# A change to a kernel

A Trainium2 kernel in raw Bass. Each change is traced through the code before it is run; then its result is given, and at the end why.

## The inputs

From the reference program:

~~~python
D_MODEL = 1024
BATCH = 1
SEQ = 256
DEPTH = 2
CHUNK = 64
N_MIXERS = 2
POOL_WINDOWS = (2, 4, 8, 16)
POOL_GROUPS = len(POOL_WINDOWS)
POOL_GW = D_MODEL // POOL_GROUPS
N_HEADS = 16
HEAD_DIM = D_MODEL // N_HEADS
LEFT_CHUNKS = 8
BAND_CHUNKS = LEFT_CHUNKS + 1
BAND = BAND_CHUNKS * CHUNK
REL_CLIP = 256
D_FF = 2816
CONV_W = 3
N_A = (DEPTH + 1) // 2
N_B = DEPTH // 2
EPS = 1e-6
DEPTH_2 = 1
RET_HEADS = 8
RET_DK = 64
RET_DV = 128
RET_CHUNK = 128
ROPE_BASE = 10000.0
SB_HEADS = 8
SB_DH = 64
SB_BLOCK = 128
PEER_HEADS = 8
N_KEYS = 128
N_EXPERTS = N_KEYS * N_KEYS
PEER_TOPK = 16
PEER_DKEY = 256
PEER_CHUNK = 128
RET_QK = RET_HEADS * RET_DK
RET_V = RET_HEADS * RET_DV
SB_W = SB_HEADS * SB_DH
IN_SIZES = (RET_QK, RET_QK, RET_V, RET_V, SB_W, SB_W, SB_W, D_MODEL, D_MODEL)
IN_WIDTH = sum(IN_SIZES)
_drawn_inputs = setup_inputs
def setup_inputs(seed=0):
    out = dict(first_inputs(seed))
    for name, value in second_inputs(seed + 1).items():
        if name != "x":
            out[name + "_2"] = value
    return out
def setup_inputs(seed=0):
    import zlib
    import numpy as np
    out = dict(_drawn_inputs(seed))
    spreads = {}
    factors = {'attn_q_norm': 8.0,
     'attn_k_norm': 8.0,
     'attn_rel_bias': 3.495,
     'ffn_conv_b': 3.16,
     'norm_attn_2': 3.824,
     'ret_q_norm_2': 7.126,
     'ret_k_norm_2': 7.228,
     'ret_group_norm_2': 20.917,
     'sb_q_norm_2': 32.76,
     'sb_k_norm_2': 30.467,
     'norm_ffn_2': 28.128}
    for name, (base, spread) in spreads.items():
        noise = np.random.default_rng([zlib.crc32(name.encode()), seed]).standard_normal(out[name].shape)
        drawn = base * np.exp(spread * noise) if base else spread * noise
        out[name] = __import__('jax').numpy.asarray(drawn.astype(out[name].dtype))
    for name, factor in factors.items():
        out[name] = (out[name] * factor).astype(out[name].dtype)
    return out
~~~

## The kernel

This version passes the check below. Parts that the changes do not touch are left out, as marked.

~~~python
import math
from contextlib import ExitStack
import numpy as np
import concourse.bass as bass
from concourse import mybir
F = mybir.dt.float32
R = mybir.dt.float32r
U32 = mybir.dt.uint32
B16 = mybir.dt.bfloat16
ALU = mybir.AluOpType
ACT = mybir.ActivationFunctionType
AX = mybir.AxisListType.X
T = 256
D = 1024
KD = D // 128
# ... lines 16 to 30 left out
    NPAR += _w
CCOL = {}
# ... lines 33 to 39 stand in the diff
def _order():
    names = [("pool", 0), ("pool", 1)]
# ... lines 42 to 75 left out
AT = {name: b for b, name in enumerate(ORDER)}
# ... lines 77 to 80 left out
ATT, MIX, PQ, UP, WP = AT["qk", 8], AT["sqk", 0], AT["pq", 0], AT["u", 0], AT["w", 0]
DIRECT = set(range(UP, WP))
_ring = [b for b in range(N_BLOCKS) if b not in OWN and b not in DIRECT]
RING = {b: q % NSPLIT for q, b in enumerate(_ring)}
AFTER = {b: _ring[q - NSPLIT] if q >= NSPLIT else None for q, b in enumerate(_ring)}
AFTER.update((ENTRY[r] + i, ENTRY[r - 1] + i if r > 1 else None) for r in range(1, 6) for i in range(2))
NSP = 64
ND = T - NSP
# ... lines 89 to 96 stand in the diff
SPARE = {WP: 0, WP + 1: 1}
def turn(b):
    return b if b < WP else b - len(SPARE)
# ... lines 100 to 113 left out
NAT_BANK = [(4, 5), (6, 7), (4, 5), (6, 7), (4, 5), (6, 7), (4, 5), (4, 5)]
NAT_LAST = [3, 7, 11, 15, 3, 7, 19, 27]
NTR_BANK = [(0, 1), (2, 3), (2, 3), (6, 7), (0, 1), (2, 3), (4, 5), (2, 3)]
# ... lines 117 to 125 left out
VT_SLOT = {21: 0, 22: 1, 25: 2, 27: 3}
STICK_SLOT = {12: (0, 1), 20: (2, 3)}
# ... lines 128 to 148 stand in the diff
    return sum(at + 2 <= c for at in QUAD)
def mixer_bank(i):
    return (6, 7)[i] if i < 2 else 4 + (i - 2) % 3
def made_at(b, end):
    return {end - 3: (b + 2, b + 3), end - 2: (b + 3, b + 4)}.get(b, (b + 2,))
def c128(i):
    return slice(128 * i, 128 * i + 128)
# ... lines 156 to 162 stand in the diff
KEYS_DONE = (1 + 5 * 24, 1 + 5 * 32)
KEY_SETS = (*range(16, 20), *range(24, 28), *range(20, 24), *range(28, 32))
def build(nc, wall, par, con, xt, rel, keys, utab, out):
    ctx = ExitStack()
    with ctx:
        def sb(name, shape, dt=F, where=None):
            return (where or ctx).enter_context(nc.sbuf_tensor(name, shape, dt))
        def sem(name):
            return ctx.enter_context(nc.semaphore(name))
        XT = sb("XT", [128, KD, T])
# ... lines 173 to 178 left out
        bank = [ctx.enter_context(nc.psum_tensor(f"ps{i}", [128, 512], F)) for i in range(8)]
# ... lines 180 to 183 left out
        def acc(m, first=0):
            return bank[first + m // 2][:, (m % 2) * T:(m % 2) * T + T]
        def con_at(name, rows=128):
            o, n = CCOL[name]
            return con[0:rows, o:o + n]
# ... lines 189 to 204 left out
        with ExitStack() as ph:
# ... lines 206 to 209 left out
            MX, NM, SE, RC = (sb(n, [128, 32], F, ph) for n in ("MX", "NM", "SE", "RC"))
# ... lines 211 to 232 left out
        with ExitStack() as ph:
# ... lines 234 to 236 left out
            RB = sb("RB", [128, 4, T], B16, ph)
            RB3 = sb("RB3", [128, T], F, ph)
# ... lines 239 to 241 left out
            GT_ = sb("GT_", [128, 2, T], F, ph)
            GG = sb("GG", [128, NGG, 448], R, ph)
            UB, VB = sb("UB", [128, NGET, D], F, ph), sb("VB", [128, NGET, D], F, ph)
            XS, YS = sb("XS", [128, D], F, ph), sb("YS", [128, D], F, ph)
# ... lines 246 to 254 stand in the diff
        OH2 = OH2[:, :, :].rearrange("p s (w i t) -> p s w i t", w=2, t=2)
        top = 128 * ND
        def scratch(m, n):
            nonlocal top
            top -= m * n
            return BIG[:, top:top + m * n].rearrange("p (m n) -> p m n", n=n)
# ... lines 261 to 267 left out
        CI, AB = scratch(8, 16).bitcast(U32), scratch(8, 16).bitcast(U32)
        IF = scratch(16, 16)
        CAND = [scratch(8, NCAND) for _ in range(2)]
        SMALL = scratch(1, 1440)[:, 0, :].bitcast(B16)
        OH, AF2, BF2 = SMALL[:, 0:2048], SMALL[:, 2048:2304], SMALL[:, 2304:2560]
# ... lines 273 to 279 stand in the diff
        d_x = [sem(f"d_x{i}") for i in range(4)]
        d_raw = [sem(f"d_raw{i}") for i in range(NRAW)]
        d_first = [sem(f"d_first{i}") for i in range(2)]
        d_tab = [sem(f"d_tab{i}") for i in range(4)]
        d_par, d_con, d_win, d_mid, d_iota, d_key, d_out = (sem(n) for n in (
            "d_par", "d_con", "d_win", "d_mid", "d_iota", "d_key", "d_out"))
        s_blk, s_hi, s_hip, s_lo, s_lop = (sem(n) for n in ("s_blk", "s_hi", "s_hip", "s_lo", "s_lop"))
        s_x, s_hh, s_hl, s_sq, s_sum, s_n1, s_ms, s_pw, s_iv, s_bc, s_rn, s_acc = (sem(n) for n in (
            "s_x", "s_hh", "s_hl", "s_sq", "s_sum", "s_n1", "s_ms", "s_pw", "s_iv", "s_bc", "s_rn", "s_acc"))
        s_const, s_bs, s_xb, s_pn, s_pm = (sem(n) for n in ("s_const", "s_bs", "s_xb", "s_pn", "s_pm"))
        s_v0, s_a1, s_v1, s_cv, s_silu, s_srn, s_v3, s_gh, s_gl = (sem(n) for n in (
            "s_v0", "s_a1", "s_v1", "s_cv", "s_silu", "s_srn", "s_v3", "s_gh", "s_gl"))
        s_ev, s_evn, s_hsum, s_hms, s_hpow, s_hinv, s_htr, s_hrt, s_hsel, s_hfin = (sem(n) for n in (
            "s_ev", "s_evn", "s_hsum", "s_hms", "s_hpow", "s_hinv", "s_htr", "s_hrt", "s_hsel", "s_hfin"))
        s_em, s_nsq, s_nq, s_nred, s_nms, s_npw, s_niv, s_nsc, s_nt, s_nev = (sem(n) for n in (
            "s_em", "s_nsq", "s_nq", "s_nred", "s_nms", "s_npw", "s_niv", "s_nsc", "s_nt", "s_nev"))
        s_mb, s_sco, s_bia, s_max, s_neg, s_exp, s_rec, s_ptr, s_pt, s_pv, s_an, s_at, s_ah, s_al = (sem(n) for n in (
            "s_mb", "s_sco", "s_bia", "s_max", "s_neg", "s_exp", "s_rec", "s_ptr", "s_pt", "s_pv", "s_an", "s_at", "s_ah",
            "s_al"))
        s_z, s_zc, s_zb, s_zx, s_zl, s_zn, s_zs, s_zt, s_za, s_ze, s_zv, s_sbh, s_sbl = (sem(n) for n in (
            "s_z", "s_zc", "s_zb", "s_zx", "s_zl", "s_zn", "s_zs", "s_zt", "s_za", "s_ze", "s_zv", "s_sbh", "s_sbl"))
        s_tab, s_rc, s_rs, s_rr, s_u1, s_ud, s_u2, s_vsum, s_vcen, s_uc, s_uq, s_ug, s_rth, s_rtl = (sem(n) for n in (
            "s_tab", "s_rc", "s_rs", "s_rr", "s_u1", "s_ud", "s_u2", "s_vsum", "s_vcen", "s_uc", "s_uq", "s_ug", "s_rth", "s_rtl"))
        s_rgs, s_gas, s_gbs, s_sbm, s_rp = (sem(n) for n in ("s_rgs", "s_gas", "s_gbs", "s_sbm", "s_rp"))
        s_xin, s_xn, s_qt, s_scm, s_sc, s_route, s_gt, s_rtr = (sem(n) for n in (
            "s_xin", "s_xn", "s_qt", "s_scm", "s_sc", "s_route", "s_gt", "s_rtr"))
        s_cand = sem("s_cand")
        d_u, d_v = ([sem(f"{n}{i}") for i in range(NGET)] for n in ("d_u", "d_v"))
# ... lines 308 to 313 stand in the diff
            if b in OWN:
                return EH[:, OWN[b], :], EL[:, OWN[b], :]
            return WH[:, RING[b], :], WL[:, RING[b], :]
        def raw(b):
            if b in SPARE:
                i = 2048 * SPARE[b]
                return OHS[:, i:i + 2048].bitcast(F)
            return RAW[:, turn(b) % NRAW, :]
# ... lines 322 to 335 left out
        def low(eng, b):
# ... lines 337 to 339 left out
            ins = eng.tensor_tensor(wl, raw(b), wh.bitcast(F), ALU.subtract)
            ins.then_inc(s_lop if LOW[b][0] else s_lo, 1)
        def sync_program(sp):
# ... lines 343 to 347 left out
            for b in range(N_BLOCKS):
                if b in SPARE:
                    continue
                if b in (WP - 1, WP + 2):
                    first = WP + (b > WP)
# ... lines 353 to 358 left out
                if b == 1:
                    sp.dma_start(WIN[:, :, :], con_at("win").rearrange("p (g c) -> p g c", g=4)).then_inc(d_win, 16)
                if b == ATT + 5:
                    sp.wait_ge(s_x, 16)
                if ATT + 7 <= b < ATT + 23 and (b - ATT - 7) % 4 == 0:
                    g = (b - ATT - 7) // 4
                    sp.dma_start(B[:, 4 * g:4 * g + 4, :], rel[:, 4 * g:4 * g + 4, :]).then_inc(d_tab[g], 16)
                if b == MIX + 5:
                    sp.wait_ge(s_x, 32)
                    for name, t in (("mask", MASK), ("tri", TRI), ("ones", ONES)):
                        sp.dma_start(t[:, :], con_at(name)).then_inc(d_mid, 16)
                    for name, t in (("cos", CS), ("sin", SN)):
                        sp.dma_start(t[:, :, :], con_at(name).rearrange("p (t d) -> p t d", t=2)).then_inc(d_mid, 16)
                    sp.dma_start(SEL1[:, :], con_at("sel1", 8)[:, 0:256]).then_inc(d_mid, 16)
                if MIX + 14 <= b < MIX + 22 and (b - MIX) % 2 == 0:
                    m = (b - MIX - 14) // 2
                    o = CCOL["decay"][0] + 768 * m
                    sp.dma_start(DEC[:, 2 * m:2 * m + 2, :], con[:, o:o + 768].rearrange("p (h c) -> p h c", h=2)).then_inc(d_tab[m], 16)
# ... lines 377 to 382 stand in the diff
            sp.wait_ge(s_ys, 1)
            sp.dma_start(out[0, 0:NSP, :], YS[0:NSP, :]).then_inc(d_out, 16)
            sp.wait_ge(s_mlow, 3)
            sp.dma_start(out[1, :, 0:512], XO[:, 2, :]).then_inc(d_out, 16)
            sp.wait_ge(s_xo, 2)
            sp.dma_start(out[0, PAIRED, :].rearrange("t (k c) -> t k c", k=2), XO[0:NSP, 0:2, :]).then_inc(d_out, 16)
            sp.wait_ge(s_mlow, 4)
            sp.dma_start(out[1, :, 512:1024], XO[:, 3, :]).then_inc(d_out, 16)
            sp.wait_ge(d_out, 64)
        def pool_program(pool):
# ... lines 393 to 448 left out
            def candidates(t_):
                tv = TV[t_].rearrange("p (h s) k -> p h s k", s=2)
                pool.wait_ge(s_route, KEYS_DONE[t_])
                o = 0
                for a, n, w in LEVELS:
                    dst = CAND[t_][:, :, o:o + n * w].rearrange("p h (a b) -> p h a b", b=w)
                    ins = pool.tensor_tensor(dst, tv[:, :, 0, a:a + n].unsqueeze(3).to_broadcast([128, 8, n, w]),
# ... lines 456 to 467 stand in the diff
                                        ).then_inc(d_v[j % NGET], 16)
            rows_of_wall = wall.rearrange("b p k -> (b p) k")
            pool.memset(ZERO[:, :], 0.0).then_inc(s_zero, 1)
            pool.wait_ge(s_zero, 1)
            pool.memset(YS[NSP:128, :], 0.0).then_inc(s_zero, 1)
# ... lines 473 to 486 stand in the diff
                wait_place(act, b)
                act.activation(halves(b)[0], raw(b), ACT.Copy).then_inc(s_hi, 1)
            def enter(r):
                b0 = ENTRY[r]
                def square(m):
                    act.activation(SQN[:, m, :], XT[:, m, :], ACT.Square).then_inc(s_sq, 1)
                if r:
                    act.wait_ge(s_n1, r)
                for m in range(KD):
# ... lines 496 to 501 left out
                    act.activation(HH[:, m, :], XT[:, m, :], ACT.Identity, scale=par_col(GAIN[r], m)).then_inc(s_hh, 1)
# ... lines 503 to 584 left out
            def group_taken(g, dst, gain):
                for i in range(2):
                    act.wait_ge(s_nt, 2 * g + i + 1)
                    o, src = dst[:, 2 * i:2 * i + 2, :].rearrange("p k t -> p (k t)"), bank[NTR_BANK[g][i]][:, :]
# ... lines 589 to 592 left out
            def exps(m):
                act.wait_ge(s_neg, m + 1)
                for i, (lo, hi) in enumerate(SPANS):
                    for a in range(2):
                        c, h = 4 * m + 2 * i + a, 2 * m + a
                        act.activation(SS[:, h, lo:hi], SS[:, h, lo:hi], ACT.Exp, bias=NM[:, c:c + 1],
                                       accum_out=SE[:, c:c + 1]).then_inc(s_exp, 1)
# ... lines 600 to 668 left out
            for n in range(3, 71):
# ... lines 670 to 710 left out
                if n in RBR_SLOT:
# ... lines 712 to 715 left out
                    act.activation(MH[:, m % 3, :], RP[:, m % 2, :], ACT.Copy).then_inc(s_gh, 1)
            enter(5)
            def query(k):
                act.wait_ge(s_blk, PQ + k + 1)
                src = bank[6 if k == 2 else 4 + k if k < 2 else 4 + (k + 1) % 2]
                act.activation(QT[:, k, :], src[:, 0:T], ACT.Copy).then_inc(s_qt, 1)
            def scores_copied(q4):
                act.wait_ge(s_iv, 24)
                for t_ in range(2):
                    act.wait_ge(s_scm, 2 * q4 + t_ + 1)
                    act.activation(SC[t_][:, 4 * q4:4 * q4 + 4, :],
                                   bank[7 - t_][:, :].rearrange("p (a b) -> p a b", b=128), ACT.Identity,
                                   scale=SM[0][:, t_:t_ + 1]).then_inc(s_sc, 1)
            def gates_exp(t_):
                act.wait_ge(s_gt, 3 * t_ + 1)
                act.activation(GT, GT, ACT.Exp).then_inc(s_gt, 1)
            def gelu(c):
                n = tokens_before(c)
# ... lines 734 to 756 stand in the diff
            def residual_taken():
                act.wait_ge(s_xin, 1)
                for k in range(2):
                    act.activation(YS[0:NSP, 512 * k:512 * k + 512], bank[k][0:64, :], ACT.Copy).then_inc(s_xe, 1)
            def sparse_x_taken():
                act.wait_ge(s_xsp, 1)
                for k in range(2):
# ... lines 764 to 769 stand in the diff
                query(l - 1)
                if l == 4:
# ... lines 772 to 779 left out
            def activations_high(c):
                if c >= NGG:
                    act.wait_ge(s_blk, WP + c - NGG + 1)
# ... lines 783 to 789 stand in the diff
                if c:
                    gelu(c - 1)
                    if c == 1:
                        scores_copied(3)
                    if UP + c + 2 >= WP:
# ... lines 795 to 797 left out
                    for i in range(meets_before(c - 1), meets_before(c)):
                        met(i, c)
                    if c == 124:
# ... lines 801 to 808 stand in the diff
            gelu(127)
            activated(NSP // GROUP - 1)
            act.wait_ge(s_tmg, tmg_of(127) + 1)
            activations_high(2)
            for c in range(127):
# ... lines 814 to 817 left out
                if c == 122:
                    act.wait_ge(s_vs, NSP)
                    act.activation(XS[0:NSP, :], YS[NSP:128, :], ACT.Copy).then_inc(s_half, 1)
            for k in range(2):
                act.wait_ge(s_acc, 12 + k + 1)
                act.activation(UB[0:NSP, 0, 512 * k:512 * k + 512], bank[k][64:128, :], ACT.Copy).then_inc(s_mlow, 1)
# ... lines 824 to 827 left out
        def tensor_program(pe):
            def mm(o, l, r, start, stop):
                return pe.matmul(o, l, r, start=start, stop=stop, skip_group_check=True)
# ... lines 831 to 844 left out
            def block(b, o, hi=HH, lo=HL, per_k=None, done_k=None):
                wait_low(pe, b)
                project(b, o, hi, lo, KD, 0, per_k, done_k).then_inc(s_blk, 1)
# ... lines 848 to 854 stand in the diff
                wh, wl = halves(b)
                for m in range(KD):
                    if free is not None and m % 2 == 0:
                        free(m // 2)
                    ins = mm3(acc(m, at), wh[:, c128(m)], wl[:, c128(m)], hi, lo, first and m % 2 == 0, False)
# ... lines 860 to 918 left out
            def turned(o, x, start, stop):
                return pe.matmul(o, x, IDENT, start=start, stop=stop, is_transpose=True, skip_group_check=True)
# ... lines 921 to 1225 left out
            def key_scores(q4):
                pe.wait_ge(d_key, 16)
                pe.wait_ge(s_qt, 4 * q4 + 4)
                for t_ in range(2):
                    if q4 == 1:
                        pe.wait_ge(s_xs, 1 + t_)
                    elif q4:
                        pe.wait_ge(s_sc, 2 * q4 - 1 + t_)
                    elif t_ == 0:
                        pe.wait_ge(s_rn, 4)
                    for l in range(4 * q4, 4 * q4 + 4):
                        ins = mm(bank[7 - t_][:, c128(l % 4)], QT[:, l, c128(t_)], KEY[:, l % 2, :], True, True)
                    ins.then_inc(s_scm, 1)
            def route_turn(t_):
                pe.wait_ge(s_gt, 3 * t_ + 3)
                pe.wait_ge(s_sc, 8)
# ... lines 1242 to 1247 stand in the diff
                pe.wait_ge(s_pp, i + 1)
                if i >= 2:
                    pe.wait_ge(s_mc, i - 1)
# ... lines 1251 to 1264 left out
            for c in range(128):
                if c < 2:
                    pe.wait_ge(s_qt, 15 + c)
                else:
# ... lines 1269 to 1275 stand in the diff
                    route_turn(TURN_SLOT[c])
                if c - 1 in QUAD_AT:
# ... lines 1278 to 1296 left out
        def vector_program(dve):
            def tt(o, a, b, op):
                return dve.tensor_tensor(o, a, b, op)
            def stt(o, a, s, b, op0, op1):
                return dve.scalar_tensor_tensor(out=o, in0=a, scalar=s, in1=b, op0=op0, op1=op1)
# ... lines 1302 to 1419 left out
            def take(n, o, src):
# ... lines 1421 to 1540 left out
            def rotated(g, t_):
                i, src = g - 6, heads(bank[NAT_BANK[g][t_]][:, :])
# ... lines 1543 to 1682 left out
            nr = 0
            def done(ins):
                nonlocal nr
                nr += 1
                ins.then_inc(s_route, 1)
            def top16(src, work, vals, idx):
# ... lines 1689 to 1693 left out
                dve.wait_ge(s_route, nr)
                done(dve.max(vals[:, 8:16], work))
                dve.wait_ge(s_route, nr)
# ... lines 1697 to 1703 left out
            def by_twos(dst, src):
                return dve.tensor_copy(dst.rearrange("p (c t) -> p c t", t=2),
                                       src.rearrange("p h k -> p (h k)").unsqueeze(2).to_broadcast([128, 128, 2]))
            def keys_top(u):
# ... lines 1708 to 1721 stand in the diff
                    done(dve.tensor_copy(UPTO, IOTA[:, 0:16]))
                    done(dve.tensor_copy(BEGIN, STARTS))
                dve.wait_ge(s_route, nr)
                done(by_twos(AF2, CI))
# ... lines 1726 to 1729 left out
                dve.wait_ge(s_route, nr)
                done(tt(AB, FIFTEEN.unsqueeze(1).to_broadcast([128, 8, 16]), AB, ALU.logical_shift_right))
                dve.wait_ge(s_route, nr)
                done(tt(AB, CI, AB, ALU.bitwise_and))
# ... lines 1734 to 1749 stand in the diff
                dve.wait_ge(s_route, nr)
                done(dve.reciprocal(SMX, SMX))
                dve.wait_ge(s_route, nr)
                tt(GT, GT, SMX.unsqueeze(2).to_broadcast([128, 8, 16]), ALU.mult).then_inc(s_gt, 1)
            def rows(t_):
                cols = c128(t_)
# ... lines 1756 to 1761 stand in the diff
                    dve.wait_ge(s_route, nr)
                    done(tt(GT_[:, 0, cols], GT_[:, 0, cols], RB[:, 2 + k, cols], ALU.subtract))
                dve.wait_ge(s_route, nr)
                done(dve.tensor_copy(RB3[:, cols], GT_[:, 0, cols]))
# ... lines 1766 to 1777 stand in the diff
                tt(ONEH[:, s, 0], row(0), keys, ALU.is_equal)
                dve.wait_ge(s_oh, i + 1)
                tt(ONEH[:, s, 1], OH2[:, s], row(2), ALU.mult)
# ... lines 1781 to 1788 stand in the diff
                n, g = tokens_before(c), tmg_of(c)
                if n:
# ... lines 1791 to 1801 stand in the diff
                if 5 <= l < 13:
                    keys_top(2 * (l - 5))
# ... lines 1804 to 1824 stand in the diff
            soft_start(0)
            choice(0)
# ... lines 1827 to 1845 stand in the diff
                tt(AS[:, g], AS[:, g], GS[:, g], ALU.mult).then_inc(s_wgt, 1)
            def summed(j):
                if j % GROUP == 0:
                    weights(j // GROUP)
                    dve.wait_ge(s_wgt, j // GROUP + 1)
                dve.wait_ge(d_v[j % NGET], 16 * (j // NGET + 1))
# ... lines 1852 to 1856 left out
                stt(YS[:, :], VB[:, j % NGET, :], AS[:, j:j + 1], YS[:, :], ALU.mult, ALU.add).then_inc(s_vs, 1)
            def activations_low(c):
                dve.wait_ge(s_gh, 2 * JF + 8 + c + 1)
                tt(GG[:, c % NGG, 64:256], BIG3[:, c, :], GG[:, c % NGG, 256:448].bitcast(F), ALU.subtract).then_inc(s_gl, 1)
            for c in range(ROUTED, 128):
                for i in range(meets_before(c - 1), meets_before(c)):
                    meet(i, c)
                gated(c - 1)
# ... lines 1865 to 1874 stand in the diff
            gated(127)
            activations_low(2)
            for c in range(127):
# ... lines 1878 to 1883 left out
                if c == 124:
                    dve.wait_ge(s_half, 1)
                    tt(YS[0:NSP, :], YS[0:NSP, :], XS[0:NSP, :], ALU.add).then_inc(s_ys, 1)
            for k in range(2):
                dve.wait_ge(s_mlow, k + 1)
                tt(XO[0:NSP, k, :], bank[k][0:64, :], UB[0:NSP, 0, 512 * k:512 * k + 512], ALU.add).then_inc(s_xo, 1)
# ... lines 1890 to 1929 left out
    for at, (name, idx) in enumerate(ORDER):
# ... lines 1931 to 1944 left out
    return np.ascontiguousarray(np.concatenate(cols, axis=1))
def _relative(table):
    q = np.arange(128)[:, None]
    at = np.concatenate([256 + q - np.arange(128)[None, :], 384 + q - np.arange(T)[None, :]], axis=1)
# ... lines 1949 to 1952 left out
def _constants():
    c = np.zeros((128, NCON), np.float32)
    def put(name, v):
        o, n = CCOL[name]
        c[:, o:o + n] = v
# ... lines 1958 to 1960 left out
    put("one", 1.0)
    put("ones", -1.0)
    col = np.arange(512)[None, :]
    put("sel1", p[:, None] == col // 128)
# ... lines 1965 to 1970 stand in the diff
        w = 2 << g
        seen = (then <= now) & (then > now - w)
        win[:, g, 0:T] = seen / np.minimum(now + 1, w) - (then == now)
        win[:, g, T:384] = (seen / w - (then == now))[:, 0:128]
# ... lines 1975 to 2010 left out
~~~

## The check

Each version is built for the chip and then run in the instruction-level simulator with its race detector on. The run must end, and the outputs must be finite and agree with the reference within bounds. A version can fail by a data race, a semaphore race, a deadlock, NaN or inf, wrong values, a read of memory that it has not written, or a refusal by the build. The simulator fills memory that was never written with NaN and refuses most reads of bytes that still belong to an earlier tile.

## Change 1, to the kernel above

~~~diff
--- before.py
+++ after.py
@@ -33,7 +33,7 @@
 NCON = 0
 for _n, _w in [("ident", 128), ("one", 1), ("tri", 128), ("ones", 128),
                ("sel1", 512), ("decay", 3072), ("mask", 128), ("cos", 128), ("sin", 128),
-               ("win", 1536), ("route", 145)]:
+               ("win", 1536), ("route", 145), ("spread", 152)]:
     CCOL[_n] = (NCON, _w)
     NCON += _w
 NCOMMON = 129
@@ -89,8 +89,12 @@
 DENSE = slice(NSP, T)
 PAIRED = slice(NSP, 128)
 NQUAD = ND // 4
-ROUTED = 33
-QUAD = [ROUTED + 1 + 37 * i // 20 for i in range(NQUAD)]
+NX = 16
+XQ = NX // 4
+EXTRA = slice(NSP, NSP + NX)
+UDENSE = slice(NSP + NX, T)
+ROUTED = 45
+QUAD = [ROUTED + 1 + 31 * i // 20 for i in range(NQUAD)]
 QUAD_AT = {c: i for i, c in enumerate(QUAD)}
 def low_on_pool(b):
     return PQ + 5 <= b < UP
@@ -128,21 +132,26 @@
 RETENTION = 31
 GATED_SLOT = {40: 0, 44: 1, 49: 2, 54: 3}
 RBR_SLOT = {57: 0, 58: 1, 60: 2, 62: 3, 64: 4, 66: 5, 68: 6, 69: 7}
-EXP_SLOT = {16: 0, 28: 1}
+EXP_SLOT = {16: 0, 31: 1}
 NGET = 3
 NGG = 3
-EARLY_SUMS = 16
-TAKEN = [("u", j) for j in range(32)]
+EARLY_DOTS = 16
+EARLY_SUMS = 8
+TAKEN = [("u", j) for j in range(EARLY_DOTS)] + [("x", k) for k in range(NX)] + [("u", j) for j in range(EARLY_DOTS, 40)]
 for _k in range(EARLY_SUMS):
-    TAKEN += [("u", 32 + 2 * _k), ("u", 33 + 2 * _k), ("v", _k)]
+    TAKEN += [("u", 40 + 3 * _k), ("u", 41 + 3 * _k), ("u", 42 + 3 * _k), ("v", _k)]
 TAKEN += [("v", j) for j in range(EARLY_SUMS, NSP)]
-N_EARLY = NSP + EARLY_SUMS
-TAKE_SLOT = {ROUTED + 93 * e // (N_EARLY - 1): TAKEN[e] for e in range(N_EARLY)}
-DOT_SLOT = {c: j for c, (kind, j) in TAKE_SLOT.items() if kind == "u"}
-SUM_SLOT = {2 + 5 * (j - EARLY_SUMS) // 2: j for j in range(EARLY_SUMS, NSP)}
+N_SLOT = NSP + NX + EARLY_SUMS - EARLY_DOTS
+TAKE_SLOT = {ROUTED + 1 + 80 * e // (N_SLOT - 1): TAKEN[EARLY_DOTS + e] for e in range(N_SLOT)}
+U_TURN = {take: n for n, take in enumerate(t for t in TAKEN if t[0] != "v")}
+DOTTED = {c: take for c, take in TAKE_SLOT.items() if take[0] != "v"}
+X_DONE = max(c for c, take in DOTTED.items() if take[0] == "x")
+SUM_SLOT = {2 + 15 * (j - EARLY_SUMS) // 7: j for j in range(EARLY_SUMS, NSP)}
 GROUP = 8
+def columns_of(i):
+    return 4 * ((i + XQ) % NQUAD)
 def tokens_before(c):
-    return 4 * meets_before(c)
+    return 4 * min(meets_before(c), NQUAD - XQ)
 def tmg_of(c):
     return sum(tokens_before(k) > 0 for k in range(c))
 def meets_before(c):
@@ -156,7 +165,9 @@
 def head_rows(a):
     return slice(64 * a, 64 * a + 64)
 SPANS = ((0, 128), (128, 384))
-TURN_SLOT = {22: 0, 33: 1}
+TURN_SLOT = {22: 0, 43: 1}
+X_TURN, X_ROWS = 5, 24
+EX_REPEATED, EX_TURNED, EX_TAKEN, EX_ROWS, EX_WANTED, EX_GELU, EX_OWN, EX_BACK = 1, 2, 4, 5, 6, 7, 8, 9
 LEVELS = [(2 ** v - 1, min(2 ** v, 17 - 2 ** v), 2 ** (4 - v)) for v in range(5)]
 NCAND = 65
 CAND_SLOT = {8: 0, 14: 1}
@@ -246,9 +257,14 @@
             IDXU, IDXV = sb("IDXU", [128, NSP], U32, ph), sb("IDXV", [128, NSP], U32, ph)
             GS, DOTS, AS = (sb(n, [128, NSP], F, ph) for n in ("GS", "DOTS", "AS"))
             ZERO = sb("ZERO", [128, 64], F, ph)
+            SPREADS, OWNA = sb("SPREADS", [128, 152], F, ph), sb("OWNA", [128, 8, 16], F, ph)
+            IDXX = sb("IDXX", [128, 16], U32, ph)
+            DOTX, AX_, GX = (sb(n, [128, 16], F, ph) for n in ("DOTX", "AX_", "GX"))
         MROT = GB[:, :, :].rearrange("p k t -> p (k t)").rearrange("p (g t c) -> p g t c", g=2, t=2)
         MASKB, IDENTB = MASK[:, 0:64].bitcast(B16), MASK[:, 64:128].bitcast(B16)
         IOTA, STARTS, FIFTEEN = ROUTE[:, 0:128], ROUTE[:, 128:144], ROUTE[:, 144:145].bitcast(U32)
+        TO_HEADS, OWN_HEAD, TO_TOKEN = SPREADS[:, 0:128], SPREADS[:, 128:136], SPREADS[:, 136:152]
+        XB, XS2 = VB[:, 0, :].rearrange("p (k t h) -> p k t h", k=KD, t=NX), VB[:, 1, :]
         BIG3 = BIG[:, :].rearrange("p (c t) -> p c t", t=ND)
         XO = XT[:, :, :].rearrange("p k t -> p (k t)").rearrange("p (b c) -> p b c", b=4)
         ONEH = OHS[:, :].rearrange("p (s a w i t) -> p s a w i t", s=2, a=4, w=2, t=2)
@@ -273,7 +289,8 @@
         DIF, SECONDS = (SMALL[:, 2560 + 128 * i:2688 + 128 * i].rearrange("p (h k) -> p h k", h=8) for i in range(2))
         BEGIN, UPTO = SMALL[:, 2816:2832], SMALL[:, 2832:2848]
         SMX = scratch(1, 8)[:, 0, :]
-        ROW = scratch(1, 128)[:, 0, :]
+        ROW, ROWV, XROW = scratch(1, 128)[:, 0, :], scratch(1, 128)[:, 0, :], scratch(1, 16)[:, 0, :]
+        XROWS = scratch(8, 16)
         OH4 = OH.rearrange("p (h a b) -> p h a b", h=8, a=16)
         PAIRS = OH.rearrange("p (c b t) -> p c b t", c=128, t=2)
         assert top // ND > ROUTED
@@ -308,6 +325,7 @@
         s_zero, s_xe, s_xsp, s_xs, s_idx, s_dot, s_act, s_wgt, s_vs, s_half, s_ys, s_mlow = (sem(n) for n in (
             "s_zero", "s_xe", "s_xsp", "s_xs", "s_idx", "s_dot", "s_act", "s_wgt", "s_vs", "s_half", "s_ys",
             "s_mlow"))
+        s_extra = sem("s_extra")
         s_oh, s_pd, s_pp, s_bt, s_mm, s_mc, s_gel, s_tmg, s_xo = (sem(n) for n in (
             "s_oh", "s_pd", "s_pp", "s_bt", "s_mm", "s_mc", "s_gel", "s_tmg", "s_xo"))
         def halves(b):
@@ -377,6 +395,7 @@
                 if b == PQ + 6:
                     sp.wait_ge(s_n1, 6)
                     sp.dma_start(ROUTE[:, :], con_at("route")).then_inc(d_iota, 16)
+                    sp.dma_start(SPREADS[:, :], con_at("spread")).then_inc(d_iota, 16)
                     sp.dma_start(KEY, keys).then_inc(d_key, 16)
             for s in range(NRAW):
                 sp.wait_ge(d_raw[s], 16 * len(range(s, N_BLOCKS - len(SPARE), NRAW)))
@@ -456,12 +475,18 @@
                                              tv[:, :, 1, 0:w].unsqueeze(2).to_broadcast([128, 8, n, w]), ALU.add)
                     o += n * w
                 ins.then_inc(s_cand, 1)
-            def gather_u(j):
-                if j >= NGET:
-                    pool.wait_ge(s_dot, j - NGET + 1)
-                pool.indirect_dma_start(UB[:, j % NGET, :], None, utab, bass.IndirectOffsetOnAxis(ap=IDXU[:, j:j + 1], axis=0)
-                                        ).then_inc(d_u[j % NGET], 16)
+            def gather_u(kind, j):
+                n = U_TURN[kind, j]
+                if n >= NGET:
+                    pool.wait_ge(s_dot, n - NGET + 1)
+                if kind == "x":
+                    pool.wait_ge(s_extra, EX_WANTED)
+                at = (IDXX if kind == "x" else IDXU)[:, j:j + 1]
+                pool.indirect_dma_start(UB[:, n % NGET, :], None, utab, bass.IndirectOffsetOnAxis(ap=at, axis=0)
+                                        ).then_inc(d_u[n % NGET], 16)
             def gather_v(j):
+                if j == 0:
+                    pool.wait_ge(s_dot, U_TURN["x", NX - 1] + 1)
                 if j >= NGET:
                     pool.wait_ge(s_vs, j - NGET + 1)
                 pool.indirect_dma_start(VB[:, j % NGET, :], None, rows_of_wall, bass.IndirectOffsetOnAxis(ap=IDXV[:, j:j + 1], axis=0)
@@ -473,14 +498,16 @@
             pool.wait_ge(s_zero, 2)
             for b in range(PQ + 3, UP - 2):
                 low_if_mine(b + 2)
+            pool.wait_ge(s_xn, 8)
+            pool.tensor_copy(XB, XT[:, :, EXTRA].unsqueeze(3).to_broadcast([128, KD, NX, 8])).then_inc(s_extra, 1)
             candidates(0)
             candidates(1)
             pool.wait_ge(s_idx, 4)
             for kind, j in TAKEN:
-                if kind == "u":
-                    gather_u(j)
+                if kind == "v":
+                    gather_v(j)
                 else:
-                    gather_v(j)
+                    gather_u(kind, j)
         def scalar_program(act):
             def high(b):
                 wait_raw(act, b)
@@ -734,23 +761,24 @@
                 act.wait_ge(s_blk, UP + c + 1)
                 src = bank[4 + (c + 1) % 2]
                 if n == 0:
-                    act.activation(BIG3[:, c, :], src[:, 0:ND], ACT.Gelu_apprx_tanh).then_inc(s_gel, 1)
+                    act.activation(BIG3[:, c, NX:ND], src[:, NX:ND], ACT.Gelu_apprx_tanh).then_inc(s_gel, 1)
                     return
-                if n < ND:
-                    act.activation(BIG3[:, c, n:ND], src[:, n:ND], ACT.Gelu_apprx_tanh)
+                if NX + n < ND:
+                    act.activation(BIG3[:, c, NX + n:ND], src[:, NX + n:ND], ACT.Gelu_apprx_tanh)
                 if tmg_of(c) >= 2:
                     act.wait_ge(s_tmg, tmg_of(c) - 1)
-                act.activation(GT_[:, c % 2, 0:n], src[:, 0:n], ACT.Gelu_apprx_tanh).then_inc(s_gel, 1)
+                act.activation(GT_[:, c % 2, 0:n], src[:, NX:NX + n], ACT.Gelu_apprx_tanh).then_inc(s_gel, 1)
             def met(i, n):
                 act.wait_ge(s_mm, i + 1)
                 src = bank[7 - i % 2][:, :].rearrange("p (t c) -> p c t", t=4)
-                act.activation(BIG3[:, n:128, 4 * i:4 * i + 4], src[:, n:128, :], ACT.Copy).then_inc(s_mc, 1)
+                at = columns_of(i)
+                act.activation(BIG3[:, n:128, at:at + 4], src[:, n:128, :], ACT.Copy).then_inc(s_mc, 1)
             def weighted(i):
                 act.wait_ge(s_oh, i + 1)
                 if i >= 2:
                     act.wait_ge(s_bt, i - 1)
                 for t in range(4):
-                    j = NSP + 4 * i + t
+                    j = NSP + columns_of(i) + t
                     ins = act.activation(ONEH[:, i % 2, 3, t // 2, :, t % 2], OH2[:, i % 2, t // 2, :, t % 2], ACT.Copy,
                                          scale=RB3[:, j:j + 1])
                 ins.then_inc(s_pp, 1)
@@ -764,6 +792,13 @@
                     for a in range(2):
                         ins = act.activation(XS[64 * a:64 * a + 64, 512 * k:512 * k + 512], bank[7 - k][0:64, :], ACT.Copy)
                     ins.then_inc(s_xs, 1)
+            def extra_x_taken():
+                act.wait_ge(s_extra, EX_TURNED)
+                for k in range(2):
+                    act.activation(XS2[:, 512 * k:512 * k + 512], bank[6 + k][:, :], ACT.Copy).then_inc(s_extra, 1)
+            def extra_activated():
+                act.wait_ge(s_dot, U_TURN["x", NX - 1] + 1)
+                act.activation(AX_[:, :], DOTX[:, :], ACT.Gelu_apprx_tanh).then_inc(s_extra, 1)
             for k in range(2):
                 query(k)
             for l in range(3, 16):
@@ -783,7 +818,7 @@
                 act.activation(GG[:, c % NGG, 0:64], BIG3[:, c, 0:64], ACT.Copy)
                 act.activation(GG[:, c % NGG, 256:448], BIG3[:, c, :], ACT.Copy).then_inc(s_gh, 1)
             def activated(q):
-                act.wait_ge(s_dot, GROUP * q + GROUP)
+                act.wait_ge(s_dot, U_TURN["u", GROUP * q + GROUP - 1] + 1)
                 act.activation(AS[:, GROUP * q:GROUP * q + GROUP], DOTS[:, GROUP * q:GROUP * q + GROUP],
                                ACT.Gelu_apprx_tanh).then_inc(s_act, 1)
             for c in range(128):
@@ -801,8 +836,15 @@
                         act.wait_ge(s_mm, NQUAD)
                         activations_high(0)
                         activations_high(1)
-                    j = DOT_SLOT.get(c - 1, 0)
-                    if j % GROUP == GROUP - 1 and j < NSP - 1:
+                    if c == X_TURN + 2:
+                        extra_x_taken()
+                    if c == ROUTED:
+                        for q in range(EARLY_DOTS // GROUP):
+                            activated(q)
+                    if c == X_DONE + 2:
+                        extra_activated()
+                    kind, j = DOTTED.get(c - 1, ("u", 0))
+                    if kind == "u" and j % GROUP == GROUP - 1 and j < NSP - 1:
                         activated(j // GROUP)
                 if c in EXP_SLOT:
                     gates_exp(EXP_SLOT[c])
@@ -848,7 +890,7 @@
             def direct(b, o):
                 wait_raw(pe, b)
                 for k in range(KD):
-                    ins = mm(o, raw(b)[:, c128(k)], XT[:, k, DENSE], k == 0, k == KD - 1)
+                    ins = mm(o, raw(b)[:, c128(k)], XT[:, k, UDENSE], k == 0, k == KD - 1)
                 ins.then_inc(s_blk, 1)
             def accumulate(b, hi, lo, first=False, free=None, at=0):
                 wait_low(pe, b)
@@ -1242,6 +1284,20 @@
                 for i, src in enumerate((I1F, I2F, GT)):
                     ins = pe.transpose(bank[7][:, c128(i)], src.rearrange("p a b -> p (a b)"), IDENT)
                 ins.then_inc(s_rtr, 1)
+            def extra_x():
+                pe.wait_ge(s_extra, EX_REPEATED)
+                pe.wait_ge(s_sc, 8)
+                for m in range(KD):
+                    ins = turned(bank[6 + m // 4][:, c128(m % 4)], XB[:, m].rearrange("p t h -> p (t h)"), m % 4 == 0, True)
+                ins.then_inc(s_extra, 1)
+            def extra_rows():
+                pe.wait_ge(s_idx, 2)
+                pe.wait_ge(s_extra, EX_TAKEN)
+                mm(bank[6][:, 0:128], TO_HEADS, ROW, True, True).then_inc(s_extra, 1)
+            def extra_turn(c):
+                pe.wait_ge(s_extra, EX_OWN)
+                mm(bank[4 + (c + 1) % 2][:, 256:272], OWNA[:, :, :].rearrange("p h k -> p (h k)"), TO_TOKEN,
+                   True, True).then_inc(s_extra, 1)
             def gate_matmuls(i):
                 o = bank[7 - i % 2]
                 pe.wait_ge(s_pd, i + 1)
@@ -1269,7 +1325,13 @@
                     pe.wait_ge(s_gel, c - 1)
                 if c == 0:
                     pe.wait_ge(s_xn, 8)
-                direct(UP + c, bank[4 + (c + 1) % 2][:, 0:ND])
+                direct(UP + c, bank[4 + (c + 1) % 2][:, NX:ND])
+                if c == X_TURN:
+                    extra_x()
+                if c == X_ROWS:
+                    extra_rows()
+                if c == X_DONE + 6:
+                    extra_turn(c)
                 if c == 0:
                     key_scores(3)
                 if c in TURN_SLOT:
@@ -1708,14 +1770,19 @@
                 q4, t_, l = u // 8, u // 4 % 2, 4 * (u // 8) + u % 4
                 dve.wait_ge(s_sc, 2 * q4 + t_ + 1)
                 top16(SC[t_][:, l, :], S2[:, 0:128], TV[t_][:, l, :], TI[t_][:, l, :])
-            def pairs_top(t_):
+            def pairs_top(t_, between=()):
                 dve.wait_ge(s_cand, t_ + 1)
                 for h in range(8):
                     top16(CAND[t_][:, h, :], S2[:, 0:NCAND], CV[:, h, :], CI[:, h, :])
+                    if h in between:
+                        dot_early()
             def soft_start(t_):
                 dve.wait_ge(s_route, nr)
                 tt(GT, CV, CV[:, :, 0:1].to_broadcast([128, 8, 16]), ALU.subtract).then_inc(s_gt, 1)
             def choice(t_):
+                def step():
+                    if t_:
+                        dot_early()
                 done(dve.tensor_copy(IF, TI[t_]))
                 ifh = IF.rearrange("p (h s) k -> p h s k", s=2)
                 if t_ == 0:
@@ -1734,16 +1801,22 @@
                 dve.wait_ge(s_route, nr)
                 done(by_twos(BF2, AB))
                 done(tt(PAIRS, one_each(AF2), all_keys(BEGIN), ALU.is_ge))
+                step()
                 dve.wait_ge(s_route, nr)
                 done(tt(OH4, OH4, of_head(DIF), ALU.mult))
+                step()
                 dve.wait_ge(s_route, nr)
                 done(dve.tensor_reduce(I1F, OH4, AX, ALU.add))
+                step()
                 dve.wait_ge(s_route, nr)
                 done(tt(PAIRS, one_each(BF2), all_keys(UPTO), ALU.is_equal))
+                step()
                 dve.wait_ge(s_route, nr)
                 done(tt(OH4, OH4, of_head(SECONDS), ALU.mult))
+                step()
                 dve.wait_ge(s_route, nr)
                 done(dve.tensor_reduce(I2F, OH4, AX, ALU.add))
+                step()
             def soft_end(t_):
                 dve.wait_ge(s_gt, 3 * t_ + 2)
                 done(dve.tensor_reduce(SMX, GT, AX, ALU.add))
@@ -1756,6 +1829,8 @@
                 dve.wait_ge(s_rtr, t_ + 1)
                 done(dve.tensor_copy(RB[:, 0:2, cols], bank[7][:, 0:T].rearrange("p (a b) -> p a b", b=128)))
                 done(dve.tensor_copy(GT_[:, 0, cols], bank[7][:, T:384]))
+                if t_ == 0:
+                    done(dve.tensor_copy(GX[:, :], bank[7][:, T + NSP:T + NSP + NX]))
                 for k in range(2):
                     dve.wait_ge(s_route, nr)
                     done(dve.tensor_copy(RB[:, 2 + k, cols], GT_[:, 0, cols]))
@@ -1766,12 +1841,13 @@
             def one_hots(i):
                 s = i % 2
                 def row(r):
-                    return RB[:, r, NSP + 4 * i:NSP + 4 * i + 4].rearrange("p (w t) -> p w t", t=2).unsqueeze(2).to_broadcast(
+                    j = NSP + columns_of(i)
+                    return RB[:, r, j:j + 4].rearrange("p (w t) -> p w t", t=2).unsqueeze(2).to_broadcast(
                         [128, 2, 128, 2])
                 keys = IREP[:, :, :].unsqueeze(1).to_broadcast([128, 2, 128, 2])
-                if i == 0:
+                if i in (0, NQUAD - XQ):
                     dve.wait_ge(s_route, nr)
-                elif i >= 2:
+                if i >= 2:
                     dve.wait_ge(s_bt, i - 1)
                     dve.wait_ge(s_pp, i - 1)
                 tt(OH2[:, s], row(1), keys, ALU.is_equal).then_inc(s_oh, 1)
@@ -1781,8 +1857,12 @@
                 tt(ONEH[:, s, 2], OH2[:, s], row(3), ALU.mult).then_inc(s_pd, 1)
             def meet(i, n):
                 src = bank[7 - i % 2][:, :].rearrange("p (t c) -> p c t", t=4)
-                dst = BIG3[:, 0:n, 4 * i:4 * i + 4]
+                at = columns_of(i)
+                dst = BIG3[:, 0:n, at:at + 4]
                 dve.wait_ge(s_bt, i + 1)
+                if i >= NQUAD - XQ:
+                    dve.tensor_copy(dst, src[:, 0:n, :]).then_inc(s_mm, 1)
+                    return
                 dve.wait_ge(s_gel, n)
                 tt(dst, dst, src[:, 0:n, :], ALU.mult).then_inc(s_mm, 1)
             def gated(c):
@@ -1791,11 +1871,11 @@
                     dve.wait_ge(s_gel, c + 1)
                     dve.wait_ge(s_mc, meets_before(c))
                     dve.wait_ge(s_mm, meets_before(c))
-                    tt(BIG3[:, c, 0:n], BIG3[:, c, 0:n], GT_[:, c % 2, 0:n], ALU.mult).then_inc(s_tmg, 1)
+                    tt(BIG3[:, c, NX:NX + n], BIG3[:, c, NX:NX + n], GT_[:, c % 2, 0:n], ALU.mult).then_inc(s_tmg, 1)
             dve.wait_ge(s_xin, 1)
             for m in range(KD):
                 stt(XT[:, m, :], XT[:, m, :], par_col("norm_ffn_2", m), RN[:, :], ALU.mult, ALU.mult).then_inc(s_xn, 1)
-            dve.wait_ge(d_iota, 16)
+            dve.wait_ge(d_iota, 32)
             done(dve.tensor_copy(IREP[:, :, :], IOTA.unsqueeze(2).to_broadcast([128, 128, 2])))
             for l in range(3, 16):
                 low_if_mine(PQ + l + 2)
@@ -1804,21 +1884,60 @@
                     keys_top(2 * (l - 5) + 1)
             def rows_wanted():
                 i1, i2 = (x.rearrange("p h k -> p (h k)") for x in (I1F, I2F))
-                for dst, a, b, first in ((IDXU, i1, i2, 0), (IDXV, i2, i1, 128 * WP)):
+                for dst, row, a, b, first in ((IDXU, ROW, i1, i2, 0), (IDXV, ROWV, i2, i1, 128 * WP)):
                     dve.wait_ge(s_route, nr)
-                    done(stt(ROW, a, 128.0, b, ALU.mult, ALU.add))
+                    done(stt(row, a, 128.0, b, ALU.mult, ALU.add))
                     if first:
                         dve.wait_ge(s_route, nr)
-                        done(dve.tensor_scalar(ROW, ROW, float(first), None, ALU.add))
+                        done(dve.tensor_scalar(row, row, float(first), None, ALU.add))
                     dve.wait_ge(s_route, nr)
-                    dve.tensor_copy(dst[0:NSP, :], ROW[0:NSP, 0:NSP]).then_inc(s_idx, 1)
-                    dve.tensor_copy(dst[NSP:128, :], ROW[0:NSP, NSP:128]).then_inc(s_idx, 1)
+                    dve.tensor_copy(dst[0:NSP, :], row[0:NSP, 0:NSP]).then_inc(s_idx, 1)
+                    dve.tensor_copy(dst[NSP:128, :], row[0:NSP, NSP:128]).then_inc(s_idx, 1)
                     dve.wait_ge(s_idx, 4 if first else 2)
             def sparse_gates():
                 gt = GT.rearrange("p h k -> p (h k)")
                 dve.wait_ge(s_gt, 3)
                 done(dve.tensor_copy(GS[0:NSP, :], gt[0:NSP, 0:NSP]))
                 done(dve.tensor_copy(GS[NSP:128, :], gt[0:NSP, NSP:128]))
+            def dot(kind, j):
+                n = U_TURN[kind, j]
+                dve.wait_ge(d_u[n % NGET], 16 * (n // NGET + 1))
+                if kind == "x":
+                    dve.wait_ge(s_extra, EX_TAKEN)
+                elif j == 0:
+                    dve.wait_ge(s_xs, 2)
+                u = UB[:, n % NGET, :]
+                of, to = (XS2, DOTX) if kind == "x" else (XS[:, :], DOTS)
+                dve.scalar_tensor_tensor(out=u, in0=u, scalar=1.0, in1=of, op0=ALU.mult, op1=ALU.mult,
+                                         accum_out=to[:, j:j + 1]).then_inc(s_dot, 1)
+            n_early = 0
+            def dot_early():
+                nonlocal n_early
+                dot(*TAKEN[n_early])
+                n_early += 1
+            def extra_wanted():
+                dve.wait_ge(s_extra, EX_ROWS)
+                done(tt(XROWS, bank[6][:, 0:128].rearrange("p (h k) -> p h k", h=8),
+                        OWN_HEAD.unsqueeze(2).to_broadcast([128, 8, 16]), ALU.mult))
+                dve.wait_ge(s_route, nr)
+                done(dve.tensor_reduce(XROW, XROWS.rearrange("p h k -> p k h"), AX, ALU.add))
+                dve.wait_ge(s_route, nr)
+                dve.tensor_copy(IDXX[:, :], XROW).then_inc(s_extra, 1)
+            def extra_own():
+                dve.wait_ge(s_extra, EX_GELU)
+                tt(OWNA[:, :, :], AX_[:, :].unsqueeze(1).to_broadcast([128, 8, 16]),
+                   OWN_HEAD.unsqueeze(2).to_broadcast([128, 8, 16]), ALU.mult).then_inc(s_extra, 1)
+            def extra_terms(c):
+                src = bank[4 + (c + 1) % 2][:, 256:272]
+                dve.wait_ge(s_extra, EX_BACK)
+                done(tt(GX[:, :], src, GX[:, :], ALU.mult))
+                for k in range(2):
+                    dve.wait_ge(s_route, nr)
+                    done(dve.tensor_copy(RB[:, 2 + k, EXTRA], GX[:, :]))
+                    dve.wait_ge(s_route, nr)
+                    done(tt(GX[:, :], GX[:, :], RB[:, 2 + k, EXTRA], ALU.subtract))
+                dve.wait_ge(s_route, nr)
+                done(dve.tensor_copy(RB3[:, EXTRA], GX[:, :]))
             for u in KEY_SETS:
                 keys_top(u)
             pairs_top(0)
@@ -1827,19 +1946,19 @@
             rows_wanted()
             soft_end(0)
             sparse_gates()
-            pairs_top(1)
+            pairs_top(1, between=(3, 5, 7))
             rows(0)
+            extra_wanted()
+            dot_early()
             soft_start(1)
+            dot_early()
             choice(1)
             soft_end(1)
+            while n_early < EARLY_DOTS - 2:
+                dot_early()
             rows(1)
-            def dot(j):
-                dve.wait_ge(d_u[j % NGET], 16 * (j // NGET + 1))
-                if j == 0:
-                    dve.wait_ge(s_xs, 2)
-                u = UB[:, j % NGET, :]
-                dve.scalar_tensor_tensor(out=u, in0=u, scalar=1.0, in1=XS[:, :], op0=ALU.mult, op1=ALU.mult,
-                                         accum_out=DOTS[:, j:j + 1]).then_inc(s_dot, 1)
+            while n_early < EARLY_DOTS:
+                dot_early()
             def weights(q):
                 g = slice(GROUP * q, GROUP * q + GROUP)
                 dve.wait_ge(s_act, q + 1)
@@ -1865,10 +1984,14 @@
                 low_if_mine(UP + c + 2)
                 if c in QUAD_AT:
                     one_hots(QUAD_AT[c])
-                if c in DOT_SLOT:
-                    dot(DOT_SLOT[c])
+                if c in DOTTED:
+                    dot(*DOTTED[c])
                 elif c in TAKE_SLOT:
                     summed(TAKE_SLOT[c][1])
+                if c == X_DONE + 4:
+                    extra_own()
+                if c == X_DONE + 8:
+                    extra_terms(X_DONE + 6)
                 if c == 125:
                     activations_low(0)
                     activations_low(1)
@@ -1965,6 +2088,9 @@
     put("tri", np.where(p[:, None] > p[None, :], -1.0, 0.0))
     starts = [sum(LEVELS[u][1] * LEVELS[u][2] for u in range(v)) + k * w for v, (_, n, w) in enumerate(LEVELS) for k in range(n)]
     put("route", np.concatenate([p, starts, np.array([15], np.uint32).view(np.float32)]).astype(np.float32)[None, :])
+    place = np.concatenate([p[:, None] == NSP + p[None, :] // 8, p[:, None] % 8 == np.arange(8)[None, :],
+                            p[:, None] // 8 == np.arange(16)[None, :]], axis=1)
+    put("spread", place)
     now, then = t[None, :], p[:, None]
     win = np.zeros((128, 4, 384))
     for g in range(4):
~~~

### Trace

1. Hunks in order.
- Constants: a 152-column "spread" block; NX=16, XQ=4; ROUTED 33→45; QUAD re-spaced.
- Slots: EXP_SLOT, TURN_SLOT, TAKEN (with "x" takes), U_TURN, DOTTED, SUM_SLOT, and columns_of with a capped tokens_before.
- Buffers: SPREADS, OWNA, IDXX, DOTX, AX_, GX. XB aliases VB slot 0 and XS2 aliases VB slot 1. ROWV, XROW and XROWS are added as scratch in BIG.
- Semaphore s_extra and a second DMA on d_iota.
- Pool: the XB copy, and gathers indexed by U_TURN.
- ACT: gelu shifted by NX; met and weighted through columns_of; extra_x_taken; extra_activated.
- PE: direct narrowed to 176 columns; extra_x, extra_rows and extra_turn on banks 6/7, 6 and 4/5.
- DVE: early dots, GX, extra_wanted, extra_own, extra_terms, and a copying meet.

2. Can s_extra be met by the wrong increments? Pool makes 1 (XB). PE `extra_x` waits 1 and makes 2. ACT waits 2 and makes 3 and 4. PE `extra_rows` waits 4 and makes 5. DVE waits 5 and makes 6. Pool's x gathers wait 6. ACT's extra_activated waits `s_dot` 32, which needs those gathers, and makes 7. DVE makes 8, PE 9. Each increment follows the previous one, so it is a single chain.

3. Take counts. TAKEN holds u0–15, x0–15, u16–39, eight groups of three u and one v (u40–63, v0–7), then v8–63. N_SLOT = 64+16+8−16 = 72. Slots are 46+80e//71: e=0 gives 46, e=15 gives 62 (X_DONE), e=71 gives 126, all distinct. U_TURN of x15 is 31. `pool.wait_ge(s_dot, n - NGET + 1)` and `d_u[n % NGET]` use the same n as `dot`, and DVE dots run in TAKEN order. SUM_SLOT runs from 2 to 2+825//7=119, before the wait at c=122.

4. Early dots: three in pairs_top(1), one after extra_wanted, one after soft_start(1), six steps in choice(1): 11. The while reaches 14, rows(1) follows, then 15 and 16. Could DVE deadlock? rows(0) needs PE c=22 and extra_wanted needs PE c=24. ACT's gates_exp(1) sits at c=31 and PE's second route_turn at c=43. PE needs only ACT's s_gel up to those points, so nothing circles back.

5. Is BIG scratch overwritten while live? gelu(46) at ACT c=47 may write scratch with n==0. At c==45 ACT runs `activated(1)`, waiting s_dot 16, and the last two dots follow rows(1). DVE's routing scratch is therefore finished, and ROW's PE reader finished before EX_ROWS. The assert `top // ND > ROUTED` now needs top of at least 8832; the allocations on lines 261–267 are left out, so that total cannot be formed.

6. VB aliases. XB is written by Pool after s_xn 8, read by the transposes, and XS2 is read by the x dots. `if j == 0: pool.wait_ge(s_dot, U_TURN["x", NX - 1] + 1)` keeps v gathers away until all are done. XB is 8·16·8 = 1024 columns; the transposed row is 8t+h, as TO_HEADS expects.

7. Arithmetic. TO_HEADS picks partition 64+p//8 of ROW; OWN_HEAD keeps head p%8; the sum over h gives row indices up to 16383. OWNA against TO_TOKEN yields [h·k, token], and GX takes `bank[7][:, T+NSP:T+NSP+NX]` = columns 320–335, tokens 64–79 of the transposed gates. columns_of(0)=16 and columns_of(44)=0. Quads 44–47 are copied by meet and met instead of multiplied; quad 44 is at c=114, long after extra_terms at c=70, with a route wait restored by `if i in (0, NQUAD - XQ)`. The values agree.

8. PSUM, banks 6 and 7. extra_x waits `s_sc` 8, so key scores have been copied. extra_rows writes bank 6 after EX_TAKEN. route_turn(0) at c=22 follows s_gel 21, after ACT's copy at c=7. rows(0) reads only bank 7 while bank 6 may be written. These close.

9. PSUM, extra_turn. X_DONE+6 = 68, so `bank[4 + (c + 1) % 2]` is bank 5, columns 256–271. Just before, `direct(UP + 68, bank 5[:, 16:192])` ends with `ins.then_inc(s_blk, 1)`. ACT's gelu(68) waits `act.wait_ge(s_blk, UP + c + 1)`, that increment, and then reads bank 5 columns 16–191 on all 128 partitions. Is extra_turn ordered before or after that read? Its wait is `pe.wait_ge(s_extra, EX_OWN)`, from DVE at c=66; gelu(68) comes later on ACT. PE does not wait for gelu(68) until c=70 through s_gel 69, and ACT does not wait for EX_BACK. Nothing orders PE's write against ACT's read.

10. Do disjoint columns rescue it? The Trainium skill's PSUM page says that two engines on one bank and quadrant at once collide even at disjoint columns, and that guarding must be by bank × quadrant, not by address. OWNA has 128 stationary columns, so the output covers all four quadrants.

11. The same bank again: extra_terms(68) on DVE at c=70 reads bank 5 columns 256–271 after EX_BACK. PE's direct(70) also targets bank 5 (4+71%2) and waits only s_gel 69 from ACT. No printed wait makes PE hold for extra_terms. gelu(70) on ACT may also read bank 5 during it. The first_mm clear drops only bits, so data survives; the bank access is still unordered.

12. Operands: the new DVE operations take at most one PSUM input, Pool touches only SBUF, and SPREADS reaches PE through DVE's `d_iota` wait of 32. Added tensors total about 1.4 KB per partition; growth is small.

13. Weighing: synchronisation, counts and values hold elsewhere. The fault expected first is bank 5 at c=68: PE's extra_turn write beside ACT's gelu(68) read, then DVE's read beside PE's direct(70). The bytes are disjoint, so a detector working by bytes alone would let it through. The forecast is a PSUM bank conflict.

Verdict before the run: it fails with a data race (chance of passing: 42 in 100).

### Result

The version failed with a data race.

~~~text
PsumBankConflict: PSUM bank conflict (core 0): Activation READ(ps5) and the earlier PE WRITE(ps5) both use PSUM bank 5, partitions 0-31, and nothing orders them: the earlier instruction is PE instruction #6654 and engine Activation is only synchronized with PE instructions through #6653.
Prior Instruction I-12547 :  PE Matmult wait:S[s_extra]>=8 out=[dt.float32@ps5_set+256:[[512, 128], [1, 16]]] in=[dt.float32@SPREADS_set+136:[[152, 128], [1, 16]], dt.float32@OWNA_set:[[128, 128], [1, 128]]] start_tensor_calc=True stop_tensor_calc=True tile_size=(128, 128) tile_position=(0, 0)  update:S[s_extra]++1
Current Instruction I-3749 : ACT Activation wait:S[s_blk]>=323 out=[dt.float32@BIG_set+13128:[[24576, 128], [1, 120]]] in=[dt.float32@ps5_set+72:[[512, 128], [1, 120]], 0, 1, 0] func=ActivationFunctionType.Gelu_apprx_tanh 
~~~

## Trying a fix

Steps 9 to 11 found it: Matmult I-12547 writes ps5 at column 256, and Activation I-3749, waiting s_blk 323, covers PE only through #6653. A repair must put extra_turn before direct(68) and its DVE read between gelu(68) and direct(70); no bank moves.

~~~diff
--- before.py
+++ after.py
@@ -168,5 +168,5 @@
 TURN_SLOT = {22: 0, 43: 1}
 X_TURN, X_ROWS = 5, 24
-EX_REPEATED, EX_TURNED, EX_TAKEN, EX_ROWS, EX_WANTED, EX_GELU, EX_OWN, EX_BACK = 1, 2, 4, 5, 6, 7, 8, 9
+EX_REPEATED, EX_TURNED, EX_TAKEN, EX_ROWS, EX_WANTED, EX_GELU, EX_OWN, EX_BACK, EX_READ = 1, 2, 4, 5, 6, 7, 8, 9, 10
 LEVELS = [(2 ** v - 1, min(2 ** v, 17 - 2 ** v), 2 ** (4 - v)) for v in range(5)]
 NCAND = 65
@@ -1326,4 +1326,8 @@
                 if c == 0:
                     pe.wait_ge(s_xn, 8)
+                if c == X_DONE + 6:
+                    extra_turn(c)
+                if c == X_DONE + 8:
+                    pe.wait_ge(s_extra, EX_READ)
                 direct(UP + c, bank[4 + (c + 1) % 2][:, NX:ND])
                 if c == X_TURN:
@@ -1331,6 +1335,4 @@
                 if c == X_ROWS:
                     extra_rows()
-                if c == X_DONE + 6:
-                    extra_turn(c)
                 if c == 0:
                     key_scores(3)
@@ -1931,5 +1933,6 @@
                 src = bank[4 + (c + 1) % 2][:, 256:272]
                 dve.wait_ge(s_extra, EX_BACK)
-                done(tt(GX[:, :], src, GX[:, :], ALU.mult))
+                tt(GX[:, :], src, GX[:, :], ALU.mult).then_inc(s_extra, 1)
+                dve.wait_ge(s_extra, EX_READ)
                 for k in range(2):
                     dve.wait_ge(s_route, nr)
@@ -1991,5 +1994,5 @@
                 if c == X_DONE + 4:
                     extra_own()
-                if c == X_DONE + 8:
+                if c == X_DONE + 7:
                     extra_terms(X_DONE + 6)
                 if c == 125:
~~~

s_gel 67 frees bank 5 for extra_turn, and s_blk after direct(68) orders it before gelu(68). gated(68) waits s_gel 69, so the DVE read follows gelu(68); s_extra 10 holds direct(70). direct's start clears bits, not columns 256 to 271. The risks are a circular wait, though DVE at c=69 needs only PE work through c=68, and a later fault that the stop hid. Passing is more likely than not. Chance of passing: 77 in 100.

The patched version passed the check.

The run confirms that the moved matmul and the `EX_READ` hold leave no conflict the check reports; the patched version was not run on a chip. The patch cures the fault with real order. It adds waits: `direct` at c = 68 now waits for `EX_OWN`, and PE at c = 70 waits for DVE's read. The try's "must" is too strong: `extra_turn` could also stay after `direct` at c = 68 if PE first waited for s_gel 69, with `direct` at c = 70 still held for DVE's read. That form was not run. No run tested the `EX_READ` hunk alone.

## Why change 1 failed

The case is decided by the PSUM rule of the Trainium skill's page "PSUM — Partial Sum Buffer": order two engines by bank and quadrant, not by address. Before the change, the `s_blk` increment sat on the last matmul into the bank before gelu's read, and it protected these lines. On a chip the fault does harm when the accesses overlap: the page gives PSUM_COLLISION and wrong reads.

The trace in hindsight. The forecast was right, by the right cause. Step 9 decided it, and step 10 adds the bank rule.

Step 4 is false where it says "PE needs only ACT's s_gel up to those points". PE also waits on DVE's `pe.wait_ge(s_idx, 2)` and on `EX_TAKEN` at c = 24, and on `pe.wait_ge(s_gt, 3 * t_ + 3)` in the turns at 22 and 43. The patched version keeps these waits and ends, so the conclusion of no cycle stands.

Step 11's second conflict, DVE's read beside `direct(70)`, was not shown by a run of its own. The printed code of the failing version bears it out, and the patched version orders both sides. Step 5's scratch total rested on left-out lines; the build ran, so the assert held.

To carry over. When a matmul is added to a PSUM bank in use, check that it is ordered against each access by another engine to the same bank and quadrants. It is ordered if that engine first waits on a semaphore raised by the added matmul or a later one, or if PE waits for that access before the added matmul. Other columns of the same bank give no protection.
